# A change to a kernel

A Trainium2 kernel in Tile. Each change is traced through the code before it is run; then its result is given, and at the end why.

## The inputs

From the reference program:

~~~python
D_MODEL = 1024
BATCH = 1
SEQ = 1024
DEPTH = 1
N_MEM = 256
MIX_WIDTH = D_MODEL
POOL_WIDTH = MIX_WIDTH // 2
POOL_GROUPS = 4
POOL_GROUP_DIM = POOL_WIDTH // POOL_GROUPS
POOL_WINDOWS = (2, 4, 8, 16)
GLA_VALUE_WIDTH = MIX_WIDTH - POOL_WIDTH
GLA_KEY_WIDTH = GLA_VALUE_WIDTH // 2
GLA_HEADS = 4
GLA_DK = GLA_KEY_WIDTH // GLA_HEADS
GLA_DV = GLA_VALUE_WIDTH // GLA_HEADS
GLA_GATE_RANK = 16
GLA_GATE_NORMALIZER = 16.0
GLA_CHUNK = 64
OFF_Q = POOL_WIDTH
OFF_K = OFF_Q + GLA_KEY_WIDTH
OFF_V = OFF_K + GLA_KEY_WIDTH
OFF_G = OFF_V + GLA_VALUE_WIDTH
OFF_R = OFF_G + GLA_GATE_RANK
IN_PROJ_WIDTH = OFF_R + GLA_VALUE_WIDTH
XATTN_HEADS = 4
XATTN_HEAD_DIM = D_MODEL // XATTN_HEADS
D_FF = 2816
CONV_WIDTH = 3
EPS = 1e-6
kernel_name = 'hybrid_pool_gla_memxattn_convffn'
_drawn_inputs = setup_inputs
def setup_inputs(seed: int = 0) -> dict:
    key = jax.random.key(seed)
    ks = jax.random.split(key, 24)
    f32 = jnp.float32
    L = DEPTH
    def nrm(k, shape, scale):
        return jax.random.normal(k, shape, f32) * scale
    def gain(k, shape):
        return 1.0 + 0.05 * jax.random.normal(k, shape, f32)
    return {
        'x': jax.random.normal(ks[0], (BATCH, SEQ, D_MODEL), f32),
        'mem': jax.random.normal(ks[1], (BATCH, N_MEM, D_MODEL), f32),
        'norm_mix_w': gain(ks[2], (L, D_MODEL)),
        'w_in': nrm(ks[3], (L, D_MODEL, IN_PROJ_WIDTH), D_MODEL ** -0.5),
        'pool_w': nrm(ks[4], (L, POOL_GROUPS, POOL_GROUP_DIM, POOL_GROUP_DIM), POOL_GROUP_DIM ** -0.5),
        'pool_scale': 0.5 + 0.05 * jax.random.normal(ks[5], (L, POOL_WIDTH), f32),
        'gk_w2': nrm(ks[6], (L, GLA_GATE_RANK, GLA_KEY_WIDTH), GLA_GATE_RANK ** -0.5),
        'gk_b': nrm(ks[7], (L, GLA_KEY_WIDTH), 0.1),
        'gla_norm_w': gain(ks[8], (L, GLA_DV)),
        'w_out': nrm(ks[9], (L, MIX_WIDTH, D_MODEL), MIX_WIDTH ** -0.5),
        'norm_xattn_w': gain(ks[10], (L, D_MODEL)),
        'norm_mem_w': gain(ks[11], (L, D_MODEL)),
        'xattn_wq': nrm(ks[12], (L, D_MODEL, D_MODEL), D_MODEL ** -0.5),
        'xattn_wkv': nrm(ks[13], (L, D_MODEL, 2 * D_MODEL), D_MODEL ** -0.5),
        'xattn_wo': nrm(ks[14], (L, D_MODEL, D_MODEL), D_MODEL ** -0.5),
        'norm_ffn_w': gain(ks[15], (L, D_MODEL)),
        'ffn_w_up': nrm(ks[16], (L, D_MODEL, 2 * D_FF), D_MODEL ** -0.5),
        'ffn_conv_w': nrm(ks[17], (L, CONV_WIDTH, 2 * D_FF), CONV_WIDTH ** -0.5),
        'ffn_conv_b': nrm(ks[18], (L, 2 * D_FF), 0.01),
        'ffn_w_down': nrm(ks[19], (L, D_FF, D_MODEL), D_FF ** -0.5),
        'norm_final_w': gain(ks[20], (D_MODEL,)),
    }
def setup_inputs(seed=0):
    import zlib
    import numpy as np
    out = dict(_drawn_inputs(seed))
    spreads = {}
    factors = {'gk_b': 3.033,
     'norm_xattn_w': 8.0,
     'norm_mem_w': 7.453,
     'ffn_conv_b': 48.639,
     'norm_ffn_w': 8.0}
    for name, (base, spread) in spreads.items():
        noise = np.random.default_rng([zlib.crc32(name.encode()), seed]).standard_normal(out[name].shape)
        drawn = base * np.exp(spread * noise) if base else spread * noise
        out[name] = __import__('jax').numpy.asarray(drawn.astype(out[name].dtype))
    for name, factor in factors.items():
        out[name] = (out[name] * factor).astype(out[name].dtype)
    return out
~~~

## The kernel

This version passes the check below. Lines that stand in the diff are not repeated here, as marked.

~~~python
from contextlib import ExitStack
import concourse.bass as bass
import concourse.tile as tile
from concourse import mybir
from concourse.masks import make_identity
from concourse._compat import with_exitstack
F32 = mybir.dt.float32
F32R = mybir.dt.float32r
AF = mybir.ActivationFunctionType
ALU = mybir.AluOpType
AX = mybir.AxisListType
PSUM = bass.MemoryType.PSUM
P = 128
T = 1024
D = 1024
KT = D // P
TB = 512
NB = T // TB
M = 256
DFF = 2816
NF = DFF // P
EPS = 1e-6
WINDOWS = (2, 4, 8, 16)
HALO = 16
OFF_Q, OFF_K, OFF_V, OFF_R = 512, 768, 1024, 1552
class Pair:
    def __init__(self, hi, lo):
        self.hi, self.lo = hi, lo
    def __getitem__(self, idx):
        return Pair(self.hi[idx], self.lo[idx])
@with_exitstack
def hybrid_layer(ctx: ExitStack, tc: tile.TileContext, x, mem, norm_mix_w, w_in, pool_w, pool_scale,
                 gk_w2, gk_b, gla_norm_w, w_out, norm_xattn_w, norm_mem_w, wq, wkv, wo,
# ... lines 34 to 41 stand in the diff
    psA = psum.enter_context(tc.tile_pool(name="psA", bufs=5, space=PSUM))
    psB = psum.enter_context(tc.tile_pool(name="psB", bufs=3, space=PSUM))
    uid = [0]
    def nm(s):
        uid[0] += 1
        return f"{s}{uid[0]}"
# ... lines 48 to 53 stand in the diff
    def sc(n):
        return small.tile([P, n], F32, tag="small", name=nm("s"))
    def bankA():
        return psA.tile([P, 512], F32, tag="psA", name=nm("pa"))
    def bankB():
        return psB.tile([P, 512], F32, tag="psB", name=nm("pb"))
    def mm3(ps, l, r, start, stop):
        nc.tensor.matmul(ps, l.hi, r.hi, start=start, stop=False)
        nc.tensor.matmul(ps, l.hi, r.lo, start=False, stop=False)
        nc.tensor.matmul(ps, l.lo, r.hi, start=False, stop=stop)
    def split(dst, src, scale=None):
        if scale is None:
            nc.scalar.activation(dst.hi, src, AF.Copy)
            nc.vector.tensor_tensor(dst.lo, src, dst.hi.bitcast(F32), ALU.subtract)
        else:
            nc.scalar.activation(dst.hi, src, AF.Copy, scale=scale)
            nc.vector.scalar_tensor_tensor(dst.lo, src, scale, dst.hi.bitcast(F32), ALU.mult, ALU.subtract)
    def cols(src, c0):
        return src[:, c0:c0 + P].rearrange("(k p) c -> p k c", p=P), KT, P
    def rows(src, k0, nk, c0, n):
        return src[k0 * P:(k0 + nk) * P, c0:c0 + n].rearrange("(k p) c -> p k c", p=P), nk, n
# ... lines 75 to 97 stand in the diff
    plan = []
    def job(specs, gen):
        j = Job(specs, gen)
        ws.specs.extend(specs)
        plan.append(j)
        return j
    def step():
        if not plan or not plan[0].open:
            return None
        j = plan[0]
        if not hasattr(j.gen, "__next__"):
            j.gen = j.gen()
        for cost in j.gen:
            return cost
        j.done = True
        plan.pop(0)
        return 0.0
    def fill(us):
        while us > 0:
            c = step()
            if c is None:
                return
            us -= c
    def finish(j):
        while not j.done:
            plan[0].open = True
            step()
# ... lines 125 to 139 stand in the diff
    class Feat:
        def __init__(self, n, nk=KT):
            self.per = 1024 // n
            self.hi = [r4(self.per, n) for _ in range(nk // self.per)]
            self.lo = [r4(self.per, n) for _ in range(nk // self.per)]
        def k(self, k):
            return Pair(self.hi[k // self.per][:, k % self.per, :], self.lo[k // self.per][:, k % self.per, :])
        def put(self, k0, nk, c0, n, src, scale=None):
            for j in range(0, nk, self.per):
                m = min(self.per, nk)
# ... lines 150 to 176 stand in the diff
        for i in range(len(tiles)):
# ... lines 178 to 188 stand in the diff
    def vg_job(b):
        def gen():
            v = vv[b] = [f4(2, 512), f4(2, 512)]
            g = gl[b] = t2(64).rearrange("p (t c) -> p t c", t=4)
            for half in range(2):
                banks = [bankA() for _ in range(4)]
                yield from proj_tok([ps[:, 0:264] for ps in banks], hmix[b], KT, 4, 264)
                for i, ps in enumerate(banks):
                    vt = v[i // 2][:, i % 2, :]
                    if half == 0:
                        nc.scalar.activation(vt[:, 0:264], ps[:, 0:264], AF.Copy)
                    else:
                        nc.vector.tensor_copy(g[:, i, :], ps[:, 248:264])
                        nc.scalar.activation(vt[:, 264:512], ps[:, 0:248], AF.Copy)
        return job([rows(w_in, kc, 4, OFF_V + half * 264, 264) for half in range(2) for kc in (0, 4)], gen)
    def feat_job(src, c0, nf, h, evac, n=TB):
# ... lines 205 to 211 stand in the diff
        def evac(f, ps):
            if f == 0:
                dst[b] = f4(2, TB)
            nc.scalar.activation(dst[b][:, f, :], ps, AF.Copy)
        return feat_job(w_in, off, 2, lambda: hmix[b], evac)
    def r_job(b):
# ... lines 218 to 224 stand in the diff
        nc.tensor.matmul(ps, poolw[:, g, :], pooled[:, 0:TB], start=True, stop=True)
        split(mixs[b].k(g), ps, pscale(g))
    def pool_job(b):
        def gen():
# ... lines 229 to 235 stand in the diff
                if b + 1 < NB:
                    nc.vector.tensor_copy(phalo[:, g, :], pt[:, TB:])
                s, o = pt, 0
                for j in range(g + 1):
                    d = 1 << j
                    o += d
                    s2 = t2()
                    nc.vector.tensor_tensor(s2[:, o:], s[:, o:], s[:, o - d:TB + HALO - d], ALU.add)
                    s = s2
                pooled = s2 = t2()
                nc.vector.scalar_tensor_tensor(pooled[:, 0:TB], s[:, HALO:], 1.0 / w, pt[:, HALO:], ALU.mult,
                                               ALU.subtract)
                if b == 0:
                    nc.vector.tensor_tensor(pooled[:, 0:w], s[:, HALO:HALO + w], invcnt[:, 0:w], ALU.mult)
                    nc.vector.tensor_tensor(pooled[:, 0:w], pooled[:, 0:w], pt[:, HALO:HALO + w], ALU.subtract)
                if pend:
                    pool_mm(*pend)
                    yield 0.9
                pend = (b, g, pooled)
            yield from spare(5.0)
            pool_mm(*pend)
        return job([cols(w_in, g * P) for g in range(4)], gen)
    def spare(us):
# ... lines 259 to 276 stand in the diff
        if f == 0:
            att["K"] = Feat(M)
        att["K"].put(f, 1, 0, M, ps.unsqueeze(1))
    def vmem_gen():
        V = att["V"] = [Pair(r4(D), r4(D)) for _ in range(2)]
        for half in range(2):
            banks = [bankA() for _ in range(2)]
            yield from proj_tok(banks, att["m"], KT, 2, 512)
# ... lines 285 to 296 stand in the diff
    for b in range(NB):
        J["vg", b] = vg_job(b)
        J["k", b] = kq_job(b, OFF_K, kf)
# ... lines 300 to 324 stand in the diff
    nc.gpsimd.dma_start(out=rows_a[0:88, :], in_=conv_w[0:2, :].rearrange("w (f p) -> (w f) p", p=P))
    nc.gpsimd.dma_start(out=rows_b[0:44, :], in_=conv_w[2, :].rearrange("(f p) -> f p", p=P))
    nc.gpsimd.dma_start(out=rows_b[44:88, :], in_=conv_b.rearrange("(f p) -> f p", p=P))
    nc.gpsimd.dma_start(out=rows_b[88:92, :], in_=pool_scale.rearrange("(f p) -> f p", p=P))
    nc.gpsimd.dma_start(out=rows_b[92:93, :], in_=gla_norm_w.rearrange("(f p) -> f p", p=P))
    gkw = const.tile([17, 256], F32, name="gkw")
    nc.gpsimd.dma_start(out=gkw[0:16, :], in_=gk_w2)
    nc.gpsimd.dma_start(out=gkw[16:17, :], in_=gk_b.rearrange("(o c) -> o c", o=1))
    poolw = const.tile([P, 4, P], F32, name="poolw")
    nc.gpsimd.dma_start(out=poolw, in_=pool_w.rearrange("g c d -> c g d"))
    tm = const.tile([P, 130], F32, name="tm")
    nc.gpsimd.memset(tm, 0.0)
    nc.gpsimd.memset(tm[0:64, 0:64], -0.0625)
    nc.gpsimd.memset(tm[64:128, 64:128], 0.0625)
    nc.gpsimd.memset(tm[0:64, 128:129], 0.0625)
    nc.gpsimd.memset(tm[64:128, 129:130], 0.0625)
    nc.gpsimd.affine_select(out=tm[0:64, 0:64], in_=tm[0:64, 0:64], pattern=[[-1, 64]], compare_op=ALU.is_gt,
                            fill=0.0, base=0, channel_multiplier=1)
    nc.gpsimd.affine_select(out=tm[64:128, 64:128], in_=tm[64:128, 64:128], pattern=[[1, 64]],
                            compare_op=ALU.is_ge, fill=0.0, base=0, channel_multiplier=-1)
    invcnt = const.tile([P, 16], F32, name="invcnt")
    for t in range(16):
# ... lines 347 to 355 stand in the diff
    vec = const.tile([P, 181], F32, name="vec")
    def make_vec():
        ps = bankB()
        nc.tensor.transpose(ps[:, 0:88], rows_a[0:88, :], ident[0:88, 0:88])
        nc.tensor.transpose(ps[:, 88:181], rows_b[0:93, :], ident[0:93, 0:93])
        nc.vector.tensor_copy(vec, ps[:, 0:181])
    def cw(j, f):
        return vec[:, j * 44 + f:j * 44 + f + 1]
    def cb(f):
        return vec[:, 132 + f:133 + f]
    def pscale(g):
        return vec[:, 176 + g:177 + g]
    gnw = vec[:, 180:181]
    def gla(b):
        lg = f4(4, 256)
        ps = bankB()
        for i in range(4):
# ... lines 373 to 378 stand in the diff
                c = 2 * j + i
# ... lines 380 to 387 stand in the diff
        v, k, q = vv[b], kf[b], qf[b]
        pend = None
        for c in range(4):
            first = b == 0 and c == 0
            cs = slice(c * P, (c + 1) * P)
            vc = v[c // 2][:, c % 2, :]
            ps = bankB()
            gm = ps[:, 0:260].rearrange("p (h i) -> p h i", h=2)
            for hp in range(2):
                nc.tensor.matmul(gm[:, hp, :], lg[:, c, hp * P:(hp + 1) * P], tm, start=True, stop=True)
            e1 = t2(260).rearrange("p (h i) -> p h i", h=2)
            nc.scalar.activation(e1, gm, AF.Exp)
            kk = t2(512)
# ... lines 401 to 407 stand in the diff
                                               ALU.mult, ALU.mult)
            nc.vector.tensor_tensor(ks, ks, k[:, :, cs], ALU.mult)
            if not first:
                for hp in range(2):
                    nc.vector.tensor_scalar(state[:, hp, :], state[:, hp, :], e1[:, hp, P:P + 1], None, ALU.mult)
            if pend:
                pend()
            yield 3.0
            ps = bankB()
            for hp in range(2):
                nc.tensor.matmul(ps[:, hp * 256:(hp + 1) * 256], ks[:, hp, :],
                                 qs[:, hp, :, :].rearrange("p h i -> p (h i)"), start=True, stop=True)
            st = t2(512)
            nc.scalar.activation(st, ps, AF.Copy)
            st3 = st.rearrange("p (h i) -> p h i", h=4)
            nc.gpsimd.affine_select(out=st3, in_=st3, pattern=[[0, 4], [1, P]], compare_op=ALU.is_ge, fill=0.0,
                                    base=0, channel_multiplier=-1)
            ps = bankB()
            for hp in range(2):
                nc.tensor.transpose(ps[:, hp * P:(hp + 1) * P], ks[:, hp, :], ident)
            nc.scalar.activation(kt, ps[:, 0:256], AF.Copy)
            yield 2.5
            po = bankB()
            for h in range(4):
                hp, hh = h // 2, h % 2
                o = po[:, h * P:(h + 1) * P]
                nc.tensor.matmul(o, st3[:, h, :], vc[:, h * P:(h + 1) * P], start=True, stop=first)
                if not first:
                    nc.tensor.matmul(o, qs[:, hp, hh, :], state[:, hp, :], start=False, stop=True)
            if not (b == NB - 1 and c == 3):
                ps = bankB()
                kv = ps.rearrange("p (h e) -> p h e", h=2)
                for hp in range(2):
                    nc.tensor.matmul(kv[:, hp, :], kt[:, hp * P:(hp + 1) * P], vc[:, hp * 256:(hp + 1) * 256],
                                     start=True, stop=True)
                for hh in range(2):
                    ps_ = slice(64 * hh, 64 * hh + 64)
                    kvd = kv[ps_, :, hh * P:(hh + 1) * P]
                    if first:
                        nc.vector.tensor_copy(state[ps_, :, :], kvd)
                    else:
                        nc.vector.tensor_tensor(state[ps_, :, :], kvd, state[ps_, :, :], ALU.add)
                for hp in range(2):
                    nc.vector.tensor_scalar(state[:, hp, :], state[:, hp, :], e1[:, hp, P + 1:P + 2], None, ALU.mult)
            on = t2(512)
            on3 = on.rearrange("p (h e) -> p h e", h=4)
            po3 = po.rearrange("p (h e) -> p h e", h=4)
# ... lines 455 to 466 stand in the diff
                ps3 = ps.rearrange("p (h e) -> p h e", h=4)
                m = t2(512).rearrange("p (h e) -> p h e", h=4)
                for j in range(2):
                    nc.vector.scalar_tensor_tensor(m[:, 2 * j:2 * j + 2, :], ps3[:, 2 * j:2 * j + 2, :], gnw,
                                                   rr[b][j][:, :, cs], ALU.mult, ALU.mult)
                mixs[b].put(4, 4, c * P, P, m)
            pend = close
# ... lines 474 to 481 stand in the diff
    finish(J["q", 0])
# ... lines 483 to 489 stand in the diff
    mixs[1] = Feat(TB)
    allow(("r", 1), ("p", 1))
# ... lines 492 to 562 stand in the diff
    def wide():
        return psA.tile([P, T], F32, tag="psA2", name=nm("pw"))
    FP = 2
    gs = [None] * NF
    def conv(ps, f):
        c = f4(T)
        nc.scalar.activation(c, ps, AF.Identity, bias=cb(f), scale=cw(2, f))
        nc.vector.scalar_tensor_tensor(c[:, 1:], ps[:, 0:T - 1], cw(1, f), c[:, 1:], ALU.mult, ALU.add)
        nc.vector.scalar_tensor_tensor(c[:, 2:], ps[:, 0:T - 2], cw(0, f), c[:, 2:], ALU.mult, ALU.add)
# ... lines 572 to 605 stand in the diff
        return job([rows(w_down, part * FP, FP, half * 512, 512) for half in range(2)], gen)
    ups, downs = [], []
    for part in range(NF // FP):
# ... lines 609 to 626 stand in the diff
def kernel(**inputs):
    import numpy as _np
    import concourse.bacc as _bacc
    from concourse.bass_utils import run_bass_kernel_spmd as _run
    nc = _bacc.Bacc("TRN2", target_bir_lowering=False, num_devices=1)
    arrays, args = {}, []
    for name in _INS:
        a = _np.ascontiguousarray(inputs[name])
        if name != "norm_final_w":
            a = a.reshape(a.shape[1:])
        arrays[f"in_{name}_dram"] = a
        args.append(nc.dram_tensor(f"in_{name}_dram", a.shape, mybir.dt.from_np(a.dtype), kind="ExternalInput").ap())
    args.append(nc.dram_tensor("out_0_dram", (T, D), F32, kind="ExternalOutput").ap())
    with tile.TileContext(nc) as tc:
        hybrid_layer(tc, *args)
    r = _run(nc, [arrays], core_ids=[0])
    return r.results[0]["out_0_dram"].reshape(1, T, D)
~~~

## The check

Each version is built for the chip and then run in the instruction-level simulator with its race detector on. The run must end, and the outputs must be finite and agree with the reference within bounds. A version can fail by a data race, a semaphore race, a deadlock, NaN or inf, wrong values, a read of memory that it has not written, or a refusal by the build. The simulator fills memory that was never written with NaN and refuses most reads of bytes that still belong to an earlier tile. Tile gives a tile its slot at its first write; tiles of one tag take their slots in the order in which the code first writes them, while other ready work may be reordered; a deadlock over slots is found when the kernel is built.

## Change 1, to the kernel above

~~~diff
--- before.py
+++ after.py
@@ -34,8 +34,8 @@
                  norm_ffn_w, w_up, conv_w, conv_b, w_down, norm_final_w, out):
     nc = tc.nc
     const = ctx.enter_context(tc.tile_pool(name="const", bufs=1))
-    big = ctx.enter_context(tc.tile_pool(name="big", bufs=36))
-    wts = ctx.enter_context(tc.tile_pool(name="wts", bufs=3))
+    big = ctx.enter_context(tc.tile_pool(name="big", bufs=40))
+    wts = ctx.enter_context(tc.tile_pool(name="wts", bufs=4))
     tmp = ctx.enter_context(tc.tile_pool(name="tmp", bufs=6))
     small = ctx.enter_context(tc.tile_pool(name="small", bufs=8))
     psum = ExitStack()
@@ -48,6 +48,8 @@
     def f4(*shape):
         return big.tile([P, *shape], F32, tag="big", name=nm("f"))
     def r4(*shape):
+        if uid[0]==1129:
+            import traceback; traceback.print_stack(limit=6)
         return big.tile([P, *shape], F32R, tag="big", name=nm("r"))
     def t2(n=528):
         return tmp.tile([P, n], F32, tag="tmp", name=nm("t"))
@@ -75,23 +77,30 @@
     class Stream:
         AHEAD = 2
         def __init__(self):
-            self.specs, self.loaded, self.pos = [], [], 0
+            self.specs, self.units, self.pos, self.raw = [], [], 0, None
         def load(self, upto):
-            while len(self.loaded) < min(upto, len(self.specs)):
-                src, a, b = self.specs[len(self.loaded)]
-                raw = wts.tile([P, a, b], F32, tag="wraw", name=nm("wr"))
-                nc.sync.dma_start(out=raw, in_=src)
-                w = Pair(wts.tile([P, a, b], F32R, tag="whi", name=nm("wh")),
-                         wts.tile([P, a, b], F32R, tag="wlo", name=nm("wl")))
-                nc.scalar.activation(w.hi, raw, AF.Copy)
-                nc.vector.tensor_tensor(w.lo, raw, w.hi.bitcast(F32), ALU.subtract)
-                self.loaded.append(w)
+            while len(self.units) < min(upto, 2 * len(self.specs)):
+                src, a, b = self.specs[len(self.units) // 2]
+                half = len(self.units) % 2
+                if half == 0:
+                    self.raw = wts.tile([P, a, b], F32, tag="wraw", bufs=2, name=nm("wr"))
+                    dma(self.raw, src)
+                raw = self.raw[:, half * (a // 2):(half + 1) * (a // 2), :]
+                w = Pair(wts.tile([P, a // 2, b], F32R, tag="whi", name=nm("wh")),
+                         wts.tile([P, a // 2, b], F32R, tag="wlo", name=nm("wl")))
+                ia = nc.scalar.activation(w.hi, raw, AF.Copy)
+                ib = nc.vector.tensor_tensor(w.lo, raw, w.hi.bitcast(F32), ALU.subtract)
+                if starting:
+                    tc.keep_in_program_order(ia)
+                    tc.keep_in_program_order(ib)
+                self.units.append(w)
         def take(self, ahead=AHEAD):
             self.load(self.pos + 1 + ahead)
-            w, self.loaded[self.pos] = self.loaded[self.pos], None
+            w, self.units[self.pos] = self.units[self.pos], None
             self.pos += 1
             return w
     ws = Stream()
+    starting = [True]
     class Job:
         def __init__(self, specs, gen):
             self.specs, self.gen, self.done, self.open = specs, gen, False, False
@@ -125,15 +134,17 @@
     def weave(chain):
         for us in chain:
             fill(us)
-    def proj_feat(ps, w, h, n=TB):
+    def proj_feat(ps, h, n=TB):
         for k in range(KT):
-            mm3(ps, w[:, k, :], h.k(k), k == 0, k == KT - 1)
+            if k % 4 == 0:
+                w = ws.take()
+            mm3(ps, w[:, k % 4, :], h.k(k), k == 0, k == KT - 1)
             yield n * 3 / 2400
     def proj_tok(banks, feat, nk, step_k, n):
-        for kc in range(0, nk, step_k):
+        for kc in range(0, nk, step_k // 2):
             w = ws.take()
             for i, ps in enumerate(banks):
-                for kk in range(step_k):
+                for kk in range(step_k // 2):
                     a = feat.k(kc + kk)
                     mm3(ps, a[:, i * P:(i + 1) * P], w[:, kk, :], kc + kk == 0, kc + kk == nk - 1)
                     yield n * 3 / 2400
@@ -150,27 +161,44 @@
                 t, o = (k0 + j) // self.per, (k0 + j) % self.per
                 split(Pair(self.hi[t][:, o:o + m, c0:c0 + n], self.lo[t][:, o:o + m, c0:c0 + n]),
                       src[:, j:j + m, :], scale)
+    class Parts:
+        def __init__(self):
+            self.parts = []
+        def k(self, k):
+            return self.parts[k // 2].k(k % 2)
     ident = const.tile([P, P], F32, name="ident")
     make_identity(nc, ident)
     halfneg = const.tile([P, 4], F32, name="halfneg")
     nc.gpsimd.memset(halfneg, -0.5)
-    def bcast_row(src):
+    def dma(dst, src):
+        ins = nc.sync.dma_start(out=dst, in_=src)
+        if starting:
+            tc.keep_in_program_order(ins)
+    def bcast_row(src, q=nc.gpsimd):
         w = f4(D)
-        nc.gpsimd.dma_start(out=w, in_=src.partition_broadcast(P))
+        ins = q.dma_start(out=w, in_=src.partition_broadcast(P))
+        if starting:
+            tc.keep_in_program_order(ins)
         return w
     def load_x(t):
         xt = f4(D)
-        nc.sync.dma_start(out=xt, in_=x[t * P:(t + 1) * P, :])
+        dma(xt, x[t * P:(t + 1) * P, :])
         return xt
     def normed(xt, wb):
         y = f4(D)
         ss = sc(1)
         nc.scalar.activation(y, xt, AF.Square, accum_out=ss)
-        nc.vector.tensor_scalar(ss, ss, 1.0 / D, EPS, ALU.mult, ALU.add)
+        nc.gpsimd.tensor_scalar(ss, ss, 1.0 / D, EPS, ALU.mult, ALU.add)
         rs = sc(1)
         nc.gpsimd.tensor_tensor(rs, ss, halfneg[:, 0:1], ALU.pow)
         nc.vector.scalar_tensor_tensor(y, xt, rs, wb, ALU.mult, ALU.mult)
         return y
+    def put_T(xn, feat, c0):
+        for q in range(2):
+            ps = bankB()
+            for j in range(4):
+                nc.tensor.transpose(ps[:, j * P:(j + 1) * P], xn[:, (4 * q + j) * P:(4 * q + j + 1) * P], ident)
+            feat.put(4 * q, 4, c0, P, ps.rearrange("p (k c) -> p k c", k=4))
     def norm_feat(tiles, wb, feat):
         ahead = normed(tiles[0](), wb)
         yield 3.0
@@ -178,11 +206,7 @@
             xn = ahead
             if i + 1 < len(tiles):
                 ahead = normed(tiles[i + 1](), wb)
-            for q in range(2):
-                ps = bankB()
-                for j in range(4):
-                    nc.tensor.transpose(ps[:, j * P:(j + 1) * P], xn[:, (4 * q + j) * P:(4 * q + j + 1) * P], ident)
-                feat.put(4 * q, 4, i * P, P, ps.rearrange("p (k c) -> p k c", k=4))
+            put_T(xn, feat, i * P)
             yield 2.5
     hmix = [None, None]
     vv, gl, kf, qf, rr, mixs = ([None, None] for _ in range(6))
@@ -205,7 +229,7 @@
         def gen():
             for f in range(nf):
                 ps = bankA()
-                yield from proj_feat(ps[:, 0:n], ws.take(), h(), n)
+                yield from proj_feat(ps[:, 0:n], h(), n)
                 evac(f, ps[:, 0:n])
         return job([cols(src, c0 + f * P) for f in range(nf)], gen)
     def kq_job(b, off, dst):
@@ -218,7 +242,7 @@
         def evac(f, ps):
             if f == 0:
                 rr[b] = [f4(2, TB), f4(2, TB)]
-            nc.scalar.activation(rr[b][f // 2][:, f % 2, :], ps, AF.Silu)
+            nc.scalar.activation(rr[b][f // 2][:, f % 2, :], ps, AF.Copy)
         return feat_job(w_in, OFF_R, 4, lambda: hmix[b], evac)
     def pool_mm(b, g, pooled):
         ps = bankB()
@@ -229,7 +253,7 @@
             pend = None
             for g, w in enumerate(WINDOWS):
                 ps = bankA()
-                yield from proj_feat(ps, ws.take(), hmix[b])
+                yield from proj_feat(ps, hmix[b])
                 pt = t2()
                 nc.vector.tensor_copy(pt[:, 0:HALO], phalo[:, g, :])
                 nc.scalar.activation(pt[:, HALO:], ps, AF.Copy)
@@ -259,18 +283,18 @@
         return
         yield
     xres = [None] * 8
-    def tok_job(src, feat, b, reload=False):
+    def tok_job(src, feat, b, c0, n, reload=False):
+        sk = 1024 // n
         def gen():
+            banks = [bankA() for _ in range(4)]
+            yield from proj_tok([ps[:, 0:n] for ps in banks], feat(), KT, sk, n)
             if reload:
                 for i in range(4):
                     xres[4 * b + i] = load_x(4 * b + i)
-            for half in range(2):
-                banks = [bankA() for _ in range(4)]
-                yield from proj_tok(banks, feat(), KT, 2, 512)
-                for i in range(4):
-                    xr = xres[4 * b + i][:, half * 512:(half + 1) * 512]
-                    nc.vector.tensor_tensor(xr, banks[i], xr, ALU.add)
-        return job([rows(src, kc, 2, half * 512, 512) for half in range(2) for kc in range(0, KT, 2)], gen)
+            for i in range(4):
+                xr = xres[4 * b + i][:, c0:c0 + n]
+                nc.vector.tensor_tensor(xr, banks[i][:, 0:n], xr, ALU.add)
+        return job([rows(src, kc, sk, c0, n) for kc in range(0, KT, sk)], gen)
     mem_t = Pair(None, None)
     att = {}
     def kmem_evac(f, ps):
@@ -285,12 +309,12 @@
             for i in range(2):
                 split(V[i][:, half * 512:(half + 1) * 512], banks[i])
     hx, oo = [None, None], [None, None]
-    def q_job(b, hf):
+    def q_job(b, hd):
         def evac(f, ps):
             if f == 0:
-                att["q", b, hf] = Feat(TB, 4)
-            att["q", b, hf].put(f, 1, 0, TB, ps.unsqueeze(1), 0.0625)
-        return feat_job(wq, hf * 512, 4, lambda: hx[b], evac)
+                att["q", b, hd] = Feat(TB, 2)
+            att["q", b, hd].put(f, 1, 0, TB, ps.unsqueeze(1), 0.0625)
+        return feat_job(wq, hd * 256, 2, lambda: hx[b], evac)
     J = {}
     J["km"] = feat_job(wkv, 0, 8, lambda: att["m"], kmem_evac, M)
     J["vm"] = job([rows(wkv, kc, 2, D + half * 512, 512) for half in range(2) for kc in range(0, KT, 2)], vmem_gen)
@@ -300,25 +324,33 @@
         J["q", b] = kq_job(b, OFF_Q, qf)
         J["r", b] = r_job(b)
         J["p", b] = pool_job(b)
-        J["wout", b] = tok_job(w_out, lambda b=b: mixs[b], b, True)
-    for b in range(NB):
-        for hf in range(2):
-            J["xq", b, hf] = q_job(b, hf)
-    for b in range(NB):
-        J["wo", b] = tok_job(wo, lambda b=b: oo[b], b)
+        for c0 in (0, 512):
+            J["wout", b, c0] = tok_job(w_out, lambda b=b: mixs[b], b, c0, 512, c0 == 0)
+    for hd in range(4):
+        J["xq", 0, hd] = q_job(0, hd)
+    for hd in range(4):
+        J["xq", 1, hd] = q_job(1, hd)
+        J["wo", 0, hd] = tok_job(wo, lambda: oo[0], 0, hd * 256, 256)
+    for c0 in (0, 512):
+        J["wo", 1, c0] = tok_job(wo, lambda: oo[1], 1, c0, 512)
     def allow(*keys):
         for k in keys:
             J[k].open = True
     def load_m(i):
         mt = f4(D)
-        nc.scalar.dma_start(out=mt, in_=mem[i * P:(i + 1) * P, :])
+        dma(mt, mem[i * P:(i + 1) * P, :])
         return mt
-    mts = [load_m(i) for i in range(2)]
-    wb_mem = bcast_row(norm_mem_w)
+    mts = [load_m(0)]
+    wb_mem = bcast_row(norm_mem_w, nc.sync)
+    mts.append(load_m(1))
     att["m"] = Feat(M)
-    weave(norm_feat([lambda i=i: mts[i] for i in range(2)], wb_mem, att["m"]))
+    xn = [normed(mts[i], wb_mem) for i in range(2)]
     ws.load(2)
-    wb_mix = bcast_row(norm_mix_w)
+    put_T(xn[0], att["m"], 0)
+    put_T(xn[1], att["m"], P)
+    xts = [load_x(i) for i in range(2)]
+    wb_mix = bcast_row(norm_mix_w, nc.sync)
+    xts += [load_x(i) for i in range(2, 4)]
     hmix[0] = Feat(TB)
     rows_a = f4(P)
     rows_b = f4(P)
@@ -347,9 +379,8 @@
         nc.gpsimd.memset(invcnt[:, t:t + 1], 1.0 / (t + 1))
     glT = const.tile([17, TB], F32, name="glT")
     nc.gpsimd.memset(glT, 1.0)
-    qbd = [const.tile([P, 2, 2, P], F32, name=f"qbd{i}") for i in range(2)]
-    for i in range(2):
-        nc.gpsimd.memset(qbd[i], 0.0)
+    qbd = const.tile([P, 2, 2, P], F32, name="qbd")
+    nc.gpsimd.memset(qbd, 0.0)
     state = const.tile([P, 2, P], F32, name="state")
     phalo = const.tile([P, 4, HALO], F32, name="phalo")
     nc.gpsimd.memset(phalo, 0.0)
@@ -373,6 +404,7 @@
             nc.tensor.transpose(ps[0:16, i * P:(i + 1) * P], gl[b][:, i, :], ident)
         nc.vector.tensor_copy(glT[0:16, :], ps[0:16, :])
         yield 1.0
+        zs = []
         for j in range(2):
             ps = bankB()
             for i in range(2):
@@ -380,8 +412,12 @@
                 nc.tensor.matmul(ps[:, i * 256:(i + 1) * 256], glT[:, c * P:(c + 1) * P], gkw, start=True, stop=True)
             a = t2(512)
             nc.scalar.activation(a, ps, AF.Abs)
+            zs.append((ps, a))
+        for ps, a in zs:
             nc.scalar.activation(a, a, AF.Exp, scale=-1.0)
+        for ps, a in zs:
             nc.scalar.activation(a, a, AF.Ln, bias=1.0)
+        for j, (ps, a) in enumerate(zs):
             nc.vector.scalar_tensor_tensor(lg[:, 2 * j:2 * j + 2, :].rearrange("p t c -> p (t c)"), ps, 0.0, a,
                                            ALU.min, ALU.subtract)
         yield 5.0
@@ -401,7 +437,7 @@
             ks = kk[:, 0:256].rearrange("p (h i) -> p h i", h=2)
             kt = kk[:, 256:512]
             nc.scalar.activation(ks, gm[:, :, 0:P], AF.Exp, scale=-1.0)
-            qs = qbd[c % 2]
+            qs = qbd
             for hh in range(2):
                 ps_ = slice(64 * hh, 64 * hh + 64)
                 nc.vector.scalar_tensor_tensor(qs[ps_, :, hh, :], q[ps_, :, cs], 0.125, e1[ps_, :, 0:P],
@@ -455,12 +491,15 @@
             nc.scalar.activation(on, po, AF.Square)
             ss = sc(4)
             nc.vector.tensor_reduce(ss, on3, AX.X, ALU.add)
-            nc.vector.tensor_scalar(ss, ss, 1.0 / P, EPS, ALU.mult, ALU.add)
+            nc.gpsimd.tensor_scalar(ss, ss, 1.0 / P, EPS, ALU.mult, ALU.add)
             rs = sc(4)
             nc.gpsimd.tensor_tensor(rs, ss, halfneg, ALU.pow)
             nc.vector.tensor_tensor(on3, po3, rs.unsqueeze(2).broadcast_to([P, 4, P]), ALU.mult)
             def close(on3=on3, c=c, cs=cs):
                 finish(J["r", b])
+                if c == 0:
+                    for t in rr[b]:
+                        nc.scalar.activation(t, t, AF.Silu)
                 ps = bankB()
                 for h in range(4):
                     nc.tensor.transpose(ps[:, h * P:(h + 1) * P], on3[:, h, :], ident)
@@ -474,8 +513,9 @@
             yield 2.0
         yield 2.0
         pend()
+    starting.clear()
     allow("km", "vm")
-    weave(norm_feat([lambda i=i: load_x(i) for i in range(4)], wb_mix, hmix[0]))
+    weave(norm_feat([lambda i=i: xts[i] for i in range(4)], wb_mix, hmix[0]))
     make_vec()
     finish(J["vm"])
     mixs[0] = Feat(TB)
@@ -483,7 +523,7 @@
     allow(("r", 0), ("p", 0))
     weave(gla(0))
     finish(J["p", 0])
-    allow(("wout", 0))
+    allow(("wout", 0, 0), ("wout", 0, 512))
     hmix[1] = Feat(TB)
     weave(norm_feat([lambda i=i: load_x(4 + i) for i in range(4)], wb_mix, hmix[1]))
     finish(J["q", 1])
@@ -492,71 +532,72 @@
     wb_x = bcast_row(norm_xattn_w)
     weave(gla(1))
     finish(J["p", 1])
-    allow(("wout", 1))
+    allow(("wout", 1, 0), ("wout", 1, 512))
     hx[0] = Feat(TB)
     weave(norm_feat([lambda i=i: xres[i] for i in range(4)], wb_x, hx[0]))
-    finish(J["wout", 1])
-    def attend(b, hf):
-        if hf == 0:
-            oo[b] = Feat(TB)
-        o, q, K, V = oo[b], att["q", b, hf], att["K"], att["V"]
-        pT = Feat(TB, 4)
-        prs = {}
-        for i in range(5):
-            if i < 4:
-                ts_ = slice(i * P, (i + 1) * P)
-                ps = bankB()
-                for hh in range(2):
-                    for kk in range(2):
-                        mm3(ps[:, hh * M:(hh + 1) * M], q.k(2 * hh + kk)[:, ts_], K.k(4 * hf + 2 * hh + kk),
-                            kk == 0, kk == 1)
-                ps3 = ps.rearrange("p (h m) -> p h m", h=2)
-                mx = sc(2)
-                nc.vector.tensor_reduce(mx, ps3, AX.X, ALU.max, negate=True)
-                pr = prs[i] = t2(512)
-                sm = sc(2)
-                for hh in range(2):
-                    nc.scalar.activation(pr[:, hh * M:(hh + 1) * M], ps3[:, hh, :], AF.Exp,
-                                         bias=mx[:, hh:hh + 1], accum_out=sm[:, hh:hh + 1])
-                rc = sc(2)
-                nc.vector.reciprocal(rc, sm)
-                for hh in range(2):
-                    nc.vector.tensor_scalar(pr[:, hh * M:(hh + 1) * M], pr[:, hh * M:(hh + 1) * M],
-                                            rc[:, hh:hh + 1], None, ALU.mult)
-            yield 1.8
-            if i > 0:
-                ps = bankB()
-                for j in range(4):
-                    nc.tensor.transpose(ps[:, j * P:(j + 1) * P], prs[i - 1][:, j * P:(j + 1) * P], ident)
-                pT.put(0, 4, (i - 1) * P, P, ps.rearrange("p (j t) -> p j t", j=4))
-        yield 2.0
-        for hh in range(2):
-            for e in range(2):
-                f = 4 * hf + 2 * hh + e
-                ps = bankA()
-                for mc in range(2):
-                    mm3(ps, V[mc][:, f * P:(f + 1) * P], pT.k(2 * hh + mc), mc == 0, mc == 1)
-                o.put(f, 1, 0, TB, ps.unsqueeze(1))
+    def attend(b, hd):
+        q, K, V = att["q", b, hd], att["K"], att["V"]
+        if hd == 0:
+            oo[b] = Parts()
+        pT = Feat(TB, 2)
+        prs = []
+        for i in range(2):
+            ps = bankB()
+            for t in range(2):
+                ts_ = slice((2 * i + t) * P, (2 * i + t + 1) * P)
+                for kk in range(2):
+                    mm3(ps[:, t * M:(t + 1) * M], q.k(kk)[:, ts_], K.k(2 * hd + kk), kk == 0, kk == 1)
+            ps3 = ps.rearrange("p (t m) -> p t m", t=2)
+            mx = sc(2)
+            nc.vector.tensor_reduce(mx, ps3, AX.X, ALU.max, negate=True)
+            pr = t2(512)
+            sm = sc(2)
+            for t in range(2):
+                nc.scalar.activation(pr[:, t * M:(t + 1) * M], ps3[:, t, :], AF.Exp,
+                                     bias=mx[:, t:t + 1], accum_out=sm[:, t:t + 1])
+            rc = sc(2)
+            nc.vector.reciprocal(rc, sm)
+            for t in range(2):
+                nc.vector.tensor_scalar(pr[:, t * M:(t + 1) * M], pr[:, t * M:(t + 1) * M],
+                                        rc[:, t:t + 1], None, ALU.mult)
+            prs.append(pr)
+            yield 1.0 + i
+        for i in range(2):
+            ps = bankB()
+            for mc in range(2):
+                for t in range(2):
+                    nc.tensor.transpose(ps[:, (2 * mc + t) * P:(2 * mc + t + 1) * P],
+                                        prs[i][:, t * M + mc * P:t * M + (mc + 1) * P], ident)
+            pT.put(0, 2, 2 * i * P, 2 * P, ps.rearrange("p (j t) -> p j t", j=2))
+            yield 1.0 + i
+        o = Feat(TB, 2)
+        oo[b].parts.append(o)
+        for e in range(2):
+            f = 2 * hd + e
+            ps = bankA()
+            for mc in range(2):
+                mm3(ps, V[mc][:, f * P:(f + 1) * P], pT.k(mc), mc == 0, mc == 1)
+            o.put(e, 1, 0, TB, ps.unsqueeze(1))
+    finish(J["wout", 1, 512])
+    allow(("xq", 0, 0))
+    hx[1] = Feat(TB)
+    weave(norm_feat([lambda i=i: xres[4 + i] for i in range(4)], wb_x, hx[1]))
     finish(J["xq", 0, 0])
-    allow(("xq", 0, 1))
-    hx[1] = Feat(TB)
-    weave(attend(0, 0))
-    weave(norm_feat([lambda i=i: xres[4 + i] for i in range(4)], wb_x, hx[1]))
-    finish(J["xq", 0, 1])
-    allow(("xq", 1, 0))
-    weave(attend(0, 1))
-    finish(J["xq", 1, 0])
-    allow(("xq", 1, 1))
-    weave(attend(1, 0))
-    finish(J["xq", 1, 1])
-    allow(("wo", 0))
-    weave(attend(1, 1))
-    finish(J["wo", 0])
-    allow(("wo", 1))
+    for hd in range(4):
+        nxt = ("xq", 0, hd + 1) if hd < 3 else ("xq", 1, 0)
+        allow(nxt)
+        weave(attend(0, hd))
+        finish(J[nxt])
+    for hd in range(4):
+        finish(J["xq", 1, hd])
+        allow(("wo", 0, hd))
+        weave(attend(1, hd))
+    finish(J["wo", 0, 3])
+    allow(("wo", 1, 0), ("wo", 1, 512))
     wb_f = bcast_row(norm_ffn_w)
     H3 = [Feat(TB)]
     weave(norm_feat([lambda i=i: xres[i] for i in range(4)], wb_f, H3[0]))
-    finish(J["wo", 1])
+    finish(J["wo", 1, 512])
     psum.close()
     psA = ctx.enter_context(tc.tile_pool(name="psA2", bufs=2, space=PSUM))
     psB = ctx.enter_context(tc.tile_pool(name="psB2", bufs=4, space=PSUM))
@@ -572,34 +613,44 @@
         return c
     def up_job(f):
         def gen():
-            if f == 0:
-                pw = [wide(), wide()]
-                w = [ws.take(), ws.take(0)]
+            pw = [wide(), wide()]
+            c = []
+            for i, off in enumerate((0, NF)):
+                u = [ws.take(0), ws.take()]
                 for b in range(NB):
-                    for i in range(2):
-                        yield from proj_feat(pw[i][:, b * TB:(b + 1) * TB], w[i], H3[b])
-                cg, cv = conv(pw[0], 0), conv(pw[1], NF)
-            else:
-                c = []
-                for off in (0, NF):
-                    w, pw = ws.take(), wide()
-                    for b in range(NB):
-                        yield from proj_feat(pw[:, b * TB:(b + 1) * TB], w, H3[b])
-                    c.append(conv(pw, off + f))
-                cg, cv = c
+                    ps = pw[i][:, b * TB:(b + 1) * TB]
+                    for k in range(KT):
+                        mm3(ps, u[k // 4][:, k % 4, :], H3[b].k(k), k == 0, k == KT - 1)
+                        yield 0.65
+                c.append(conv(pw[i], off + f))
+            cg, cv = c
             nc.scalar.activation(cg, cg, AF.Silu)
             nc.vector.tensor_tensor(cg, cg, cv, ALU.mult)
             gs[f] = Pair(r4(T), r4(T))
             split(gs[f], cg)
         return job([cols(w_up, (off + f) * P) for off in (0, NF)], gen)
+    def down_last(part):
+        def gen():
+            u = [ws.take(0) for _ in range(4)]
+            for t in range(8):
+                for half in range(2):
+                    ps = bankB()
+                    for i in range(FP):
+                        mm3(ps, gs[part * FP + i][:, t * P:(t + 1) * P], u[2 * half + i][:, 0, :],
+                            i == 0, i == FP - 1)
+                        yield 0.65
+                    xr = xres[t][:, half * 512:(half + 1) * 512]
+                    nc.vector.tensor_tensor(xr, ps, xr, ALU.add)
+                nc.sync.dma_start(out=out[t * P:(t + 1) * P, :], in_=normed(xres[t], wb_n))
+        return job([rows(w_down, part * FP, FP, half * 512, 512) for half in range(2)], gen)
     def down_job(part):
         def gen():
             for half in range(2):
-                w = ws.take()
+                u = [ws.take(0), ws.take()]
                 for t in range(8):
                     ps = bankB()
                     for i in range(FP):
-                        mm3(ps, gs[part * FP + i][:, t * P:(t + 1) * P], w[:, i, :], i == 0, i == FP - 1)
+                        mm3(ps, gs[part * FP + i][:, t * P:(t + 1) * P], u[i][:, 0, :], i == 0, i == FP - 1)
                         yield 0.65
                     xr = xres[t][:, half * 512:(half + 1) * 512]
                     nc.vector.tensor_tensor(xr, ps, xr, ALU.add)
@@ -609,18 +660,16 @@
         ups += [up_job(part * FP + i) for i in range(FP)]
         if part > 0:
             downs.append(down_job(part - 1))
-    downs.append(down_job(NF // FP - 1))
+    downs.append(down_last(NF // FP - 1))
     ws.load(ws.pos + 2)
     H3.append(Feat(TB))
     ups[0].open = True
     n3 = norm_feat([lambda i=i: xres[4 + i] for i in range(4)], wb_f, H3[1])
     for us in n3:
         fill(min(us, 2.0))
+    wb_n = bcast_row(norm_final_w)
     for j in list(plan):
         finish(j)
-    wb_n = bcast_row(norm_final_w)
-    for t in range(8):
-        nc.sync.dma_start(out=out[t * P:(t + 1) * P, :], in_=normed(xres[t], wb_n))
 _INS = ["x", "mem", "norm_mix_w", "w_in", "pool_w", "pool_scale", "gk_w2", "gk_b", "gla_norm_w", "w_out",
         "norm_xattn_w", "norm_mem_w", "xattn_wq", "xattn_wkv", "xattn_wo", "norm_ffn_w", "ffn_w_up",
         "ffn_conv_w", "ffn_conv_b", "ffn_w_down", "norm_final_w"]
~~~

### Trace

1. The hunks in order.
 - Pools: `big` 36 to 40 slots, `wts` 3 to 4.
 - `r4`: a stack print when `uid[0]==1129`.
 - `Stream`: half-size units; `wraw` with `bufs=2`; `starting` and `keep_in_program_order`.
 - `proj_feat` and `proj_tok`: take half units.
 - `Parts`, `dma`, `put_T`; `ss` arithmetic moves to gpsimd.
 - `r_job`: evacuates by Copy; Silu moves into `close`.
 - `tok_job`: per column range. `q_job`: per head.
 - Startup loads reordered; one `qbd`; `gla` groups Abs, Exp and Ln.
 - `attend`: rewritten per head, with a new schedule of `allow` and `finish`.
 - `up_job`: one loop for every f. `down_last`: new. `wb_n` loaded earlier.

2. Space, in bytes per partition. `big` is 40*4096 = 163840. The widest weight spec is `rows(w_in, kc, 4, ..., 264)`, so `wraw` is 2*4224 = 8448, and `whi` plus `wlo` are 8*2112 = 16896. `tmp` is 6*2112 = 12672 and `small` is 8*32 = 256. The constants at 32-byte padding are ident 512, halfneg 32, gkw 1024, poolw 2048, tm 544, invcnt 64, vec 736, glT 2048, qbd 2048, state 1024, phalo 256, in sum 10336. The total is 212448. The Trainium skill's SBUF page gives about 208 KiB usable, 212992. It fits by 544 bytes, with any hidden constants of the builder unknown.

3. Do units match takes? `cols` gives a=8, so two units of four k, and `if k % 4 == 0` takes twice per f. vg's specs have a=4, two units each; `range(0, 8, 2)` takes four per half from two specs. vm's specs have a=2, eight takes from four specs. For wo at n=256, `sk` is 4, so four takes from two specs. All agree.

4. Do four `whi` slots suffice? In `up_job`, `u = [ws.take(0), ws.take()]` holds two units and loads two ahead, which makes four. The next pair's load comes after the matmuls of the first pair, so its slots are freed by earlier reads. In `down_last`, units 0 and 1 were loaded ahead and units 2 and 3 reuse the slots of the preceding down job. Its index `u[2 * half + i]` matches the order half 0 (i=0, 1), half 1 (i=0, 1). `wraw` needs a spec two back, both halves of which were converted earlier.

5. GLA details. One `qbd` is rewritten each chunk; only its diagonal halves are written, so the memset zeros stay, and Tile tracks the write after the earlier reads. `zs` holds two of three psB banks and two of six tmp tiles. Silu in `close` runs once, at c == 0, after `finish(J["r", b])`, over tiles that four evacuations filled completely. The gpsimd `tensor_scalar` touches `ss`, which is in SBUF, so the engine may access it.

6. Do 40 slots deadlock in `attend`? At attend(0,2): xres 8, hx 16, K and V 8, finished parts 4, q(0,2) 2, pT 2, total 40. xq(0,3)'s first evacuation is its ninth step. The fills make 2, 4, 2 and 4 steps, so it falls in the fourth, after q(0,2)'s last score read; two slots come free. `o` then needs two while pT is still held. The e=1 matmuls read pT and V and write another bankA, so they do not depend on `o` and may run first, releasing pT. No cycle appears. attend(1,2) counts 8+8+8+8+2+2+4 = 40, and q(1,2) frees two for `o`. The FFN counts xres 8, H3 16, two broadcast rows, gs 8 and conv 2, which is 36.

7. The PSUM total after `psum.close()`: two `wide` tiles of two banks and four psB2 banks make eight, so it fits.

8. `up_job(0)` beside `n3`. Before the change, f == 0 ran `for b` outside `for i`, so sixteen mm3 used H3[0] before any used H3[1]. Now the order is `for i` outside, `for b` inside: eight mm3 on H3[0], then eight on H3[1], then the value half. Can the ninth step come before H3[1] is written?

9. Before that loop, `finish(J["wo", 1, 512])` has emptied the plan of every earlier job, so plan[0] is ups[0], opened by `ups[0].open = True`. `n3` first yields 3.0, and `fill(min(us, 2.0))` gets 2.0. Each step costs 0.65, and three leave 0.05, so each fill makes four steps.
 - First fill: steps 1 to 4, b=0, k=0..3. No column of H3[1] is written yet, none is read.
 - `put_T(xn, feat, 0)` writes columns 0..127 for all eight k. Second fill: steps 5 to 8, b=0, k=4..7.
 - `put_T` at 128 writes columns 128..255. Third fill: step 9 is b=1, k=0.

10. Step 9 runs `mm3(ps, u[k // 4][:, k % 4, :], H3[b].k(k), ...)`. `H3[1].k(0)` is `self.hi[0][:, 0, :]`, all 512 columns. Columns 256..511 are written only by the `put_T` calls of i=2 and i=3, which stand later in the code. Steps 9 to 12 read k=0..3 with half the columns absent. In the fourth fill, after i=2, steps 13 to 16 read k=4..7 with columns 384..511 absent.

11. Does anything restore the order? Tile derives dependencies from the order in which accesses are traced: the matmul is recorded first, so the later `put` becomes a write that waits for the read. Reordering cannot move that write ahead. H3[1]'s tiles got their slots at the i=0 put, and slots of `big` have been reused many times, so columns 256..511 hold bytes of earlier tiles. In the old loop sixteen steps of b=0 (cost 0.64, also four per fill) exactly filled the four fills before the last put; the new loop halves that margin.

12. Remaining places. `wb_n` is loaded before `finish` reaches `down_last`, its only user. `normed(xres[t], wb_n)` follows both halves' adds for t, and part 10 is the last addition. `Parts.k` reads parts[k // 2], all four of which are appended before wo of that b opens. `tc.keep_in_program_order` is not defined in the printed lines; its behaviour is not judged. The stack print alters no instruction.

13. Weighing: space and slots are tight but close on the counts. Step 10 is certain on every schedule, since the traced order places the matmul before the write of half its moving operand. The forecast is a refused read of bytes not written in that tile, in the first up projection on H3[1]. A slot deadlock at build, which would come sooner, remains the lesser possibility.

Verdict before the run: it reads memory that it has not written, or goes out of bounds (chance of passing: 4 in 100).

### Result

The version read memory that it had not written, or went out of bounds.

~~~text
RuntimeError: Attempt to read data for sbuf tensor r1130_5911 (id: 884) accessed memory that's potentially conflicting with
  - r846_4258 (line 53, id: 672)
~~~

## Trying a fix

Step 10 found this fault. The read tensor `r1130_5911` is, by a count of names back from the `H3.append(Feat(TB))` line, likely the first high tile of `H3[1]`; `r846_4258` (line 53, id 672) is the earlier tile whose bytes the unwritten columns still hold.

~~~diff
--- before.py
+++ after.py
@@ -616,5 +616,14 @@
             pw = [wide(), wide()]
             c = []
-            for i, off in enumerate((0, NF)):
+            if f == 0:
+                u = [ws.take(0) for _ in range(4)]
+                for b in range(NB):
+                    for i in range(2):
+                        ps = pw[i][:, b * TB:(b + 1) * TB]
+                        for k in range(KT):
+                            mm3(ps, u[2 * i + k // 4][:, k % 4, :], H3[b].k(k), k == 0, k == KT - 1)
+                            yield 0.65
+                c = [conv(pw[0], 0), conv(pw[1], NF)]
+            for i, off in enumerate((0, NF) if f else ()):
                 u = [ws.take(0), ws.take()]
                 for b in range(NB):
~~~

The first up job now spends sixteen steps on `H3[0]`. Four fills of four steps precede the last `put_T`, so step 17, the first on `H3[1]`, follows it in program order. Four units are held at once, exactly the four `whi` and `wlo` slots, and nothing is loaded ahead until their matmuls are recorded. Space is unchanged. The main risk is a fault in the later phases that the first one hid. Chance of passing: 88 in 100.

The patched version passed the check.

The run confirms that the reordered first up job removes the refused read, and that the version builds and agrees with the reference; the patched version was not run on a chip. It cures the fault. It gives up the single loop for `f == 0` and the loading ahead at that job's last `take`. The margin is exact: one step more per fill would bring the fault back. The printed code shows no other place to mend. Which tile `r1130` is was counted partly over left-out lines.

## Why change 1 failed

The deciding rule comes from the code order and the message: a read traced before its write gets no dependency on it, so the order in which the generators are interleaved must already be right. Before the change, the special branch for `f == 0`, with `for b` outside, protected these lines. It put every b=0 step ahead of the first use of `H3[1]`. A chip would be harmed (not run), since the matmul would multiply stale bytes.

The trace in hindsight. The forecast was right. Steps 8 to 10 decided it, and they hold; step 11 adds why nothing restores the order. The failing run reached execution, so the build's doubts in steps 2 and 6, the 544 spare bytes and a slot deadlock, are settled for the failing version, as is whether `tc.keep_in_program_order` builds, left open in step 12. The patched version passed, so no later fault was hidden behind this one under this check.

To carry over. When a loop nest inside a generator that is interleaved with its producer is reordered, recount how many steps run before each producer write and compare the first read of the late operand with the columns written by then.
